# A change to a kernel

A Trainium2 kernel in Tile. Each change is traced through the code before it is run; then its result is given, and at the end why.

## The inputs

From the reference program:

~~~python
D_MODEL = 1024
BATCH = 1
SEQ = 256
DEPTH = 2
GRID_W = 64
CTX_LEN = 256
EPS = 1e-6
MLA_HEADS = 8
Q_LORA = 256
KV_LORA = 128
QK_NOPE = 64
QK_ROPE = 32
V_HEAD = 64
QK_HEAD = QK_NOPE + QK_ROPE
ROPE_BASE = 10000.0
Q_BLOCK = 128
FNET_GROUPS = 4
FNET_GROUP_DIM = 64
FNET_C = FNET_GROUPS * FNET_GROUP_DIM
CONV_C = 256
CONV_W = 31
N_BRANCH = 3
PEER_HEADS = 8
N_KEYS = 128
N_EXPERTS = N_KEYS * N_KEYS
D_KEY = 128
PEER_TOPK = 16
PEER_CHUNK = 128
KV_IN = KV_LORA + QK_ROPE
REST_SPLITS = [Q_LORA, Q_LORA + FNET_C, Q_LORA + FNET_C + 2 * CONV_C]
IN_COLS = KV_IN + Q_LORA + FNET_C + 2 * CONV_C + N_BRANCH * D_MODEL
HEAD_DIM = 64
N_HEADS = D_MODEL // HEAD_DIM
SWA_Q_HEADS = N_HEADS // 2
SWA_KV_HEADS = max(1, SWA_Q_HEADS // 4)
MOBA_HEADS = N_HEADS - SWA_Q_HEADS
SWA_WIDTH = SWA_Q_HEADS * HEAD_DIM
SWA_KV_WIDTH = SWA_KV_HEADS * HEAD_DIM
MOBA_WIDTH = MOBA_HEADS * HEAD_DIM
MIX_WIDTH = SWA_WIDTH + MOBA_WIDTH
SWA_WINDOW = 128
SWA_BLOCK = 128
MOBA_BLOCK = 256
def setup_inputs(seed=0):
    out = dict(first_inputs(seed))
    for name, value in second_inputs(seed + 1).items():
        if name != "x":
            out[name + "_2"] = value
    return out
def setup_inputs(seed=0):
    import zlib
    import numpy as np
    out = dict(_drawn_inputs(seed))
    spreads = {}
    factors = {'ctx': 3.669,
     'g_norm1': 6.839,
     'g_ckv': 8.0,
     'g_cq': 8.0,
     'g_qn': 8.0,
     'g_kn': 8.0,
     'b_dw': 6.181,
     'g_cln': 8.0,
     'b_cln': 8.0,
     'g_norm2': 4.405,
     'ada_b_2': 8.919,
     'mix_b_in_2': 20.298,
     'attn_sinks_2': 18.407,
     'group_gain_2': 22.096,
     'norm_pre_2': 6.517,
     'norm_post_2': 7.055}
    for name, (base, spread) in spreads.items():
        noise = np.random.default_rng([zlib.crc32(name.encode()), seed]).standard_normal(out[name].shape)
        drawn = base * np.exp(spread * noise) if base else spread * noise
        out[name] = __import__('jax').numpy.asarray(drawn.astype(out[name].dtype))
    for name, factor in factors.items():
        out[name] = (out[name] * factor).astype(out[name].dtype)
    return out
~~~

## The kernel

This version passes the check below. Parts that the changes do not touch are left out, as marked.

~~~python
import math
from contextlib import ExitStack
import numpy as np
import concourse.bass as bass
import concourse.bacc as bacc
import concourse.tile as tile
from concourse import mybir
from concourse.bass_utils import run_bass_kernel_spmd
F32 = mybir.dt.float32
F32R = mybir.dt.float32r
U32 = mybir.dt.uint32
I32 = mybir.dt.int32
AF = mybir.ActivationFunctionType
OP = mybir.AluOpType
AX = mybir.AxisListType
PSUM = bass.MemoryType.PSUM
DRAM = bass.MemoryType.DRAM
P = 128
D = 1024
T = 256
L = 2
EPS = 1e-6
NH = 8
QKH = 96
DFF = 2816
NF = DFF // P
NEG = -1e30
LOW = -3.0e38
STAIR = [16 // (i + 1) for i in range(16)]
NCAND = sum(STAIR)
SHIFT = 383
def _layout(parts):
    off, o = {}, 0
    for name, n in parts:
        off[name] = (o, o + n)
        o += n
    return off, o
VOFF, NV = _layout(
# ... lines 39 to 47 left out
COFF, NC = _layout(
# ... lines 49 to 53 left out
NCR = COFF["cs"][0]
def _constants():
    c = np.zeros((P, NC), np.float32)
    def put(name, a):
        a = np.asarray(a, np.float32)
        c[: a.shape[0], COFF[name][0] : COFF[name][0] + a.shape[1]] = a
# ... lines 60 to 65 left out
    col = np.tile(np.arange(64, dtype=np.float32), rows)
# ... lines 67 to 69 left out
    sgn = np.tile(np.concatenate([-np.ones(8), np.ones(8)]), 2)
# ... lines 71 to 74 left out
    cs = np.zeros((P, 2, P))
# ... lines 76 to 80 left out
    at = 2 * np.pi * (np.outer(kt, kt) % T) / T
# ... lines 82 to 92 left out
    return c
def _blocks(w, cols=None):
    k, m = w.shape
    return w.reshape(k // P, P, m // P, P).transpose(2, 1, 0, 3)
def _pieces(w):
    k, m = w.shape
    return np.ascontiguousarray(
        w.reshape(k // P, P, m // P, P).transpose(2, 0, 1, 3).reshape(-1, 8, P, P).transpose(0, 2, 1, 3)
    )
def _col(v):
    return np.asarray(v).reshape(-1, P).T
def prepare(i):
# ... lines 105 to 110 left out
    def put(name, v):
        vecs[:, VOFF[name][0] : VOFF[name][1]] = v
    sel = {}
    q = np.arange(160, 416)
    zf = np.arange(416, 672)
    za, zgt = np.arange(672, 928), np.arange(928, 1184)
    zg = np.arange(1184, 4256)
    wincols = np.concatenate([np.arange(128), q, zf, zgt, za, zg])
    kcol = np.arange(512, 640).reshape(2, 64)
    mixcols = np.concatenate(
        [np.arange(512), kcol[0], kcol[0], kcol[1], kcol[1], np.arange(640, 768), np.arange(768, 1280),
         np.arange(1280, 1792), np.arange(1792, 2304)]
    )
    for l in range(L):
# ... lines 125 to 138 left out
    a["vecs"] = vecs
    def mod(w):
        n = w.shape[1] // 512
        w = w.reshape(2, 4, P, n, 2, T).transpose(3, 4, 0, 2, 1, 5)
        return np.ascontiguousarray(w).reshape(n * 4, P, 8, P)
# ... lines 144 to 174 left out
    a["wmi"] = np.concatenate([_pieces(i["mix_w_in_2"][l][:, mixcols]) for l in range(L)])
    a["wmo"] = np.concatenate([_pieces(i["mix_w_out_2"][l]) for l in range(L)])
    a["gqk"] = np.stack([i["g_qn"], i["g_kn"]], axis=1)
    a["sinks"] = i["attn_sinks_2"]
    a["relb"] = i["rel_bias_2"]
    return {k: np.ascontiguousarray(v) for k, v in a.items()}
def interleave(main, filler, ratio):
    owed = 0.0
    for cost in main:
        owed += cost * ratio
        while owed > 0:
            c = next(filler, None)
            if c is None:
                owed = -1e18
                break
            owed -= c
class Kernel:
    def __init__(self, tc, A, out, ctx, stop=None):
        self.tc, self.nc, self.A, self.out, self.ctx, self.stop = tc, tc.nc, A, out, ctx, stop
        self.n = 0
        self.filler = iter(())
    def fill(self, n):
        for _ in range(n):
            next(self.filler, None)
    def uid(self, s):
        self.n += 1
        return f"{s}_{self.n}"
    def pool(self, name, bufs=1, **k):
        return self.tc.tile_pool(name=name, bufs=bufs, reuse_waits="tile", **k)
    def t(self, pool, shape, tag, dt=F32, bufs=None):
        return pool.tile(shape, dt, name=self.uid(tag), tag=tag, bufs=bufs)
    def ps(self, tag):
        return self.t(self.psum, [P, 512], tag, bufs=self.psb[tag])
    def v(self, name):
        a, b = VOFF[name]
        return self.vecs[:, a:b]
    def c(self, name):
        a, b = COFF[name]
        return self.consts[:, a:b]
    def cload(self, tile_, name, n=1):
        a = COFF[name][0]
        self.nc.sync.dma_start(tile_, self.A["consts"][:, a : a + tile_.shape[1]])
    def setup(self):
        nc, A = self.nc, self.A
        e = self.ctx.enter_context
        self.cp = e(self.pool("cp"))
        self.wp = e(self.pool("wp"))
        self.sm = e(self.pool("sm"))
        self.psum = e(self.pool("psum", space=PSUM))
        self.dram = e(self.pool("dram", space=DRAM))
        self.psb = {"mm": 3, "sc": 2, "tr": 1, "nm": 1, "ad": 1}
        cp = self.cp
        self.consts = self.t(cp, [P, NCR], "consts")
        self.vecs = self.t(cp, [P, NV], "vecs")
        ct = self.t(cp, [P, 8, 3], "ct")
        nc.sync.dma_start(ct, A["ct"])
        nc.sync.dma_start(self.consts, A["consts"][:, 0:NCR])
# ... lines 232 to 239 left out
        nc.scalar.activation(th, ct, AF.Tanh, scale=0.5)
# ... lines 241 to 248 left out
        self.mod1 = [self.t(cp, [P, 48, 2], f"mod1_{l}") for l in range(L)]
        self.mod2 = [self.t(cp, [P, 72, 1], f"mod2_{l}") for l in range(L)]
    def split(self, src, h, l):
        self.nc.scalar.activation(h, src, AF.Copy)
        self.nc.vector.tensor_sub(l, src, h.bitcast(F32))
    def raw(self, ap):
        r = self.t(self.wp, [P, 8, P], "raw", bufs=5)
        self.nc.sync.dma_start(r, ap)
        return r
    def piece(self, ap):
        r = self.raw(ap)
        h = self.t(self.wp, [P, 8, P], "wh", F32R, bufs=2)
        l = self.t(self.wp, [P, 8, P], "wl", F32R, bufs=2)
        self.split(r, h, l)
        return h, l
    def stream(self, name, first):
        state = {}
        def get(blk):
            p = blk // 8
            if state.get("p") != p:
                state["p"], state["t"] = p, self.piece(self.A[name][first + p])
            h, l = state["t"]
            return h[:, blk % 8], l[:, blk % 8]
        return get
    def mm3(self, out, wh, wl, xh, xl, start, stop):
        mm = self.nc.tensor.matmul
        mm(out, wh, xh, start=start, stop=False)
        mm(out, wh, xl, start=False, stop=False)
        mm(out, wl, xh, start=False, stop=stop)
    def linear(self, get, nk, ms, rhs, evac, n=T):
        for m in ms:
            blocks = [get(m * nk + k) if nk != 8 else None for k in range(0)]
            pss = [self.ps("mm") for _ in rhs]
            for k in range(nk):
                wh, wl = get(m * nk + k)
                for ps, (xh, xl) in zip(pss, rhs):
                    self.mm3(ps[:, :n], wh, wl, xh(k), xl(k), k == 0, k == nk - 1)
            evac(m, *[ps[:, :n] for ps in pss])
    def adaln(self, name, first, groups, mod, cpad, bias, ns):
        nc = self.nc
        for g in groups:
            pm = self.ps("ad")
# ... lines 291 to 303 left out
            pt = self.ps("ad")
# ... lines 305 to 317 left out
            yield 1.0
    def gains(self, mod, s, g, gv, tag):
        o = self.t(self.sm, [P, 8], tag)
        self.nc.vector.scalar_tensor_tensor(o, mod[:, 8 * g : 8 * g + 8, s], 1.0, gv, op0=OP.add, op1=OP.mult)
        return o
    def sumsq_begin(self):
        return {"ps": self.ps("nm"), "n": 0}
    def sumsq_add(self, st, ap, last):
        nc = self.nc
        sq = self.t(self.sm, [P, T], "sq", bufs=3)
        nc.scalar.activation(sq, ap, AF.Square)
        nc.tensor.matmul(st["ps"][:, :T], self.ones, sq, start=st["n"] == 0, stop=last)
        st["n"] += 1
    def rstd_of(self, ps, n):
# ... lines 332 to 338 left out
            )
        r = self.t(self.sm, [P, 2], "dgr", bufs=2)
        nc.gpsimd.tensor_tensor(r, dg, self.nhalf[:, 0:2], op=OP.pow)
        dm = self.t(self.sm, [P, 2, P], "dm", bufs=2)
        for i in range(2):
            nc.vector.tensor_scalar(dm[:, i, :], self.ident, r[:, i : i + 1], math.sqrt(n), op0=OP.mult, op1=OP.mult)
        rb = self.ps("nm")
        for i in range(2):
            nc.tensor.matmul(rb[:, i * P : (i + 1) * P], self.ones, dm[:, i, :], start=True, stop=True)
        return rb[:, :T]
    def rms(self, aps, n):
        st = self.sumsq_begin()
        for j, ap in enumerate(aps):
            self.sumsq_add(st, ap, j == len(aps) - 1)
        return self.rstd_of(st["ps"][:, :T], n)
    def scaled_split(self, x, rb, a, sh, h, l):
        nc = self.nc
        u = self.t(self.sm, [P, T], "nu", bufs=3)
        nc.vector.scalar_tensor_tensor(u, x, a, rb, op0=OP.mult, op1=OP.mult)
        if sh is None:
            nc.scalar.activation(h, u, AF.Copy)
            nc.vector.tensor_sub(l, u, h.bitcast(F32))
        else:
            nc.scalar.activation(h, u, AF.Identity, bias=sh)
            nc.vector.scalar_tensor_tensor(l, u, sh, h.bitcast(F32), op0=OP.add, op1=OP.subtract)
    def norm_mod(self, cols, a, sh, h, l):
        x = [self.xt[:, d, cols] for d in range(8)]
        rb = self.rms(x, D)
        for d in range(8):
            self.scaled_split(x[d], rb, a[:, d : d + 1], sh[:, d : d + 1], h(d), l(d))
    def qk_norm(self, pool, t, nh, ssq_extra=None):
        pass
    def rope(self, z, tt, pool, shape3):
        nc = self.nc
        n = shape3
# ... lines 374 to 385 left out
        nc.vector.tensor_tensor(z, z, tmp, op=OP.add)
    def transpose_heads(self, src, dst, rows):
        nc = self.nc
        for h0 in (0, 4):
            pt = self.ps("tr")
            for j in range(4):
                nc.tensor.transpose(pt[:rows, j * P : (j + 1) * P], src[:, h0 + j, :], self.ident)
            src_v = pt[:rows, :].rearrange("p (a b) -> p a b", a=4)
            if h0 == 0:
                nc.scalar.activation(dst(h0), src_v, AF.Copy)
            else:
                nc.vector.tensor_copy(dst(h0), src_v)
    def kv_part(self, l, st):
        nc, mp = self.nc, self.mp
        ckv, krT = st["ckv"], st["krT"]
        wukv = self.t(self.wp, [P, 8, P], "raw", bufs=5).rearrange("p a b -> p (a b)")
        nc.sync.dma_start(wukv, self.A["wukv"][l])
        rb = self.rms([ckv], 128)
        cn = ckv
        nc.vector.scalar_tensor_tensor(cn, ckv, self.v(f"gckv{l}"), rb, op0=OP.mult, op1=OP.mult)
        for tt in range(2):
            tile_i = 2 * st["s"] + tt
            kr = self.t(mp, [P, 1, 32], "kr", bufs=2)
            pt = self.ps("tr")
            nc.tensor.transpose(pt[:, 0:32], krT[:, tt * P : (tt + 1) * P], self.ident[:32, :32])
            nc.scalar.activation(kr[:, 0, :], pt[:, 0:32], AF.Copy)
            ssr = self.t(mp, [P, 2], "ssr", bufs=2)
            j32 = self.t(mp, [P, 32], "j32", bufs=1)
            nc.vector.scalar_tensor_tensor(
                j32, kr[:, 0, :], 1.0, kr[:, 0, :], op0=OP.mult, op1=OP.mult, accum_out=ssr[:, 0:1]
            )
            nc.vector.tensor_tensor(kr[:, 0, :], kr[:, 0, :], self.gqk[:, 1, 64:96], op=OP.mult)
            if st["s"] == 0:
                self.rope(kr, tt, mp, 1)
            kt = self.t(mp, [P, 8, QKH], "kt", bufs=1)
            sq = self.t(mp, [P, 4, T], "w4", bufs=2).rearrange("p a b -> p (a b)")[:, 0:512].rearrange("p (h c) -> p h c", h=8)
            for half in range(2):
                pk = self.ps("sc")
                nc.tensor.matmul(
                    pk, cn[:, tt * P : (tt + 1) * P], wukv[:, half * 512 : half * 512 + 512], start=True, stop=True
                )
                pv = pk.rearrange("p (h c) -> p h c", h=4)
                hh = slice(4 * half, 4 * half + 4)
                nc.scalar.activation(self.vsb[:, tile_i, hh, :], pv[:, :, 64:128], AF.Copy)
                nc.scalar.activation(sq[:, hh, :], pv[:, :, 0:64], AF.Square)
                nc.vector.tensor_copy(kt[:, hh, 0:64], pv[:, :, 0:64])
            ss = self.t(mp, [P, 8], "ss", bufs=2)
            nc.vector.tensor_reduce(ss, sq, axis=AX.X, op=OP.add)
            nc.vector.tensor_scalar(ss, ss, ssr[:, 0:1], 1.0 / QKH, op0=OP.add, op1=OP.mult)
            nc.gpsimd.tensor_scalar(ss, ss, EPS, None, op0=OP.add)
            rk = self.t(mp, [P, 8], "rk", bufs=2)
            nc.gpsimd.tensor_tensor(rk, ss, self.nhalf[:, 0:8], op=OP.pow)
            nc.vector.tensor_tensor(
                kt[:, :, 0:64], kt[:, :, 0:64], rk.unsqueeze(2).to_broadcast([P, 8, 64]), op=OP.mult
            )
            nc.vector.tensor_tensor(
                kt[:, :, 0:64], kt[:, :, 0:64], self.gqk[:, 1, 0:64].unsqueeze(1).to_broadcast([P, 8, 64]), op=OP.mult
            )
            nc.vector.tensor_tensor(
                kt[:, :, 64:96], kr.to_broadcast([P, 8, 32]), rk.unsqueeze(2).to_broadcast([P, 8, 32]), op=OP.mult
            )
            self.transpose_heads(kt, lambda h0: self.kT[:QKH, h0 : h0 + 4, tile_i * P : (tile_i + 1) * P], QKH)
    def q_part(self, l, st):
        nc, mp = self.nc, self.mp
        cq = st["cq"]
        rb = self.rms([cq[:, 0], cq[:, 1]], 256)
# ... lines 452 to 466 left out
                pq = self.ps("sc")
# ... lines 468 to 486 left out
        return qT
    def attention(self, l, st):
        nc, mp = self.nc, self.mp
        qT = self.q_part(l, st)
        kts = [0, 1, 2, 3] if st["s"] == 0 else [2, 3]
        nk = len(kts) * P
        k0 = kts[0] * P
        scale = QKH ** -0.5
        aoh = self.t(mp, [P, 4, T], "aoh", F32R, bufs=1)
        aol = self.t(mp, [P, 4, T], "aol", F32R, bufs=1)
        st["ao"] = (aoh, aol)
        yield 6.0
        for hp in range(4):
            po = self.ps("nm")
            for h in (2 * hp, 2 * hp + 1):
                o0 = 64 * (h % 2)
                for qt in range(2):
                    sc = self.ps("sc")
                    nc.tensor.matmul(
                        sc[:, :nk], qT[:QKH, h, qt * P : (qt + 1) * P], self.kT[:QKH, h, k0 : k0 + nk], start=True, stop=True
                    )
                    p = self.softmax(mp, sc[:, :nk], nk, scale)
                    pt = self.ps("tr")
                    for j in range(len(kts)):
                        nc.tensor.transpose(pt[:, j * P : (j + 1) * P], p[:, j * P : (j + 1) * P], self.ident)
                    pT = self.t(mp, [P, 4, P], "pT", bufs=2)
                    nc.scalar.activation(pT.rearrange("p a b -> p (a b)")[:, :nk], pt[:, :nk], AF.Copy)
                    for j, kt in enumerate(kts):
                        nc.tensor.matmul(
                            po[o0 : o0 + 64, qt * P : (qt + 1) * P], self.vsb[:, kt, h, :], pT[:, j, :],
                            start=j == 0, stop=j == len(kts) - 1,
                        )
                    yield 2.0
            nc.scalar.activation(aoh[:, hp], po[:, :T], AF.Copy)
            nc.vector.tensor_sub(aol[:, hp], po[:, :T], aoh[:, hp].bitcast(F32))
    def softmax(self, pool, sc, nk, scale):
        nc = self.nc
        mx = self.t(self.sm, [P, 4], "mx", bufs=4)
        nc.vector.reduce_max(mx[:, 0:1], sc, axis=AX.X)
        nc.vector.tensor_scalar(mx[:, 1:2], mx[:, 0:1], -scale, None, op0=OP.mult)
        p = self.t(pool, [P, 512], "p", bufs=2)
        nc.scalar.activation(p[:, :nk], sc, AF.Exp, bias=mx[:, 1:2], scale=scale, accum_out=mx[:, 2:3])
        nc.vector.reciprocal(mx[:, 3:4], mx[:, 2:3])
        nc.vector.tensor_scalar(p[:, :nk], p[:, :nk], mx[:, 3:4], None, op0=OP.mult)
        return p
    def fnet(self, l, st):
        nc, mp = self.nc, self.mp
        zf = st["zf"]
        cs = self.t(mp, [P, T], "cs", bufs=1)
        self.cload(cs, "cs")
        ctn = self.t(mp, [P, 4, T], "w4", bufs=2)
        self.cload(ctn.rearrange("p a b -> p (a b)"), "ct")
        ab = self.t(mp, [P, 4, T], "w4", bufs=2).rearrange("p (a b) c -> p a b c", a=2)
        for cc in range(2):
            for tt in range(2):
                pz = self.ps("sc")
                nc.tensor.matmul(pz[:, :T], zf[:, cc, tt * P : (tt + 1) * P], cs, start=True, stop=True)
                nc.scalar.activation(ab[:, tt, cc, :], pz[:, :T], AF.Copy)
        fh = self.t(mp, [P, 2, T], "fh", F32R, bufs=1)
        fl = self.t(mp, [P, 2, T], "fl", F32R, bufs=1)
        st["f"] = (fh, fl)
        for cc in range(2):
            pf = self.ps("sc")
            for tt in range(2):
                for j in range(2):
                    nc.tensor.matmul(
                        pf[:, :T], ab[:, tt, cc, j * P : (j + 1) * P], ctn[:, 2 * j + tt, :],
                        start=tt == 0 and j == 0, stop=tt == 1 and j == 1,
                    )
            nc.scalar.activation(fh[:, cc], pf[:, :T], AF.Copy)
            nc.vector.tensor_sub(fl[:, cc], pf[:, :T], fh[:, cc].bitcast(F32))
        yield 8.0
    def conv(self, l, st):
        nc, mp = self.nc, self.mp
        u = st["u"]
        w = self.v(f"wdw{l}")
        acc = self.t(mp, [P, 4, T], "w4", bufs=2)[:, 0:2]
        for cc in range(2):
            nc.vector.tensor_scalar(
                acc[:, cc], u[:, cc, 0:T], w[:, cc * 31 : cc * 31 + 1], self.v(f"bdw{l}")[:, cc : cc + 1],
                op0=OP.mult, op1=OP.add,
            )
        for k in range(1, 31):
            for cc in range(2):
                nc.vector.scalar_tensor_tensor(
                    acc[:, cc], u[:, cc, k : k + T], w[:, cc * 31 + k : cc * 31 + k + 1], acc[:, cc],
                    op0=OP.mult, op1=OP.add,
                )
            yield 0.7
        pm = self.ps("nm")
        for cc in range(2):
            nc.tensor.matmul(pm[:, :T], self.ones, acc[:, cc], start=cc == 0, stop=cc == 1)
        for cc in range(2):
            nc.vector.scalar_tensor_tensor(
                acc[:, cc], pm[:, :T], -1.0 / 256, acc[:, cc], op0=OP.mult, op1=OP.add
            )
        rb = self.rms([acc[:, 0], acc[:, 1]], 256)
        vh = self.t(mp, [P, 2, T], "vh", F32R, bufs=1)
        vl = self.t(mp, [P, 2, T], "vl", F32R, bufs=1)
        st["v"] = (vh, vl)
        for cc in range(2):
            g, b = self.v(f"gcln{l}")[:, cc : cc + 1], self.v(f"bcln{l}")[:, cc : cc + 1]
            y = self.t(self.sm, [P, T], "nu", bufs=3)
            nc.vector.scalar_tensor_tensor(y, acc[:, cc], g, rb, op0=OP.mult, op1=OP.mult)
            nc.vector.tensor_scalar(y, y, b, None, op0=OP.add)
            th = self.t(self.sm, [P, T], "sq", bufs=3)
            nc.scalar.activation(th, y, AF.Tanh, scale=0.5)
            nc.vector.scalar_tensor_tensor(y, th, 1.0, y, op0=OP.add, op1=OP.mult)
            nc.scalar.activation(vh[:, cc], y, AF.Copy, scale=0.5)
            nc.vector.scalar_tensor_tensor(
                vl[:, cc], y, 0.5, vh[:, cc].bitcast(F32), op0=OP.mult, op1=OP.subtract
            )
        yield 4.0
    def mixer(self, l):
        nc = self.nc
        with ExitStack() as es:
            mp = self.mp = es.enter_context(self.pool(f"mp{l}"))
            self.gqk = self.t(mp, [P, 2, QKH], "gqk")
            nc.sync.dma_start(
                self.gqk.rearrange("p a b -> p (a b)"), self.A["gqk"][l].rearrange("a b -> (a b)").partition_broadcast(P)
            )
            self.kT = self.t(mp, [P, 8, 512], "kT")
            self.vsb = self.t(mp, [P, 4, 8, 64], "vsb")
            for s in (1, 0):
                self.mixer_stream(l, s)
    def mixer_stream(self, l, s):
        nc, mp = self.nc, self.mp
        st = {"s": s}
        cols = slice(s * T, s * T + T)
        mod = self.mod1[l]
        a = self.gains(mod, s, 1, self.v(f"g1{l}"), f"ga{s}")
        h = self.t(mp, [P, 2, 8, T], "hs", F32R, bufs=2)
        self.norm_mod(cols, a, mod[:, 0:8, s], lambda d: h[:, 0, d], lambda d: h[:, 1, d])
        rhs = (lambda k: h[:, 0, k], lambda k: h[:, 1, k])
        st["ckv"] = self.t(mp, [P, T], "ckv", bufs=1)
        st["krT"] = self.t(mp, [32, T], "krT", bufs=1)
        win = self.stream("win", 33 * l)
        def e0(m, ps):
            nc.scalar.activation(st["ckv"], ps, AF.Copy)
        self.linear(win, 8, [0], [rhs], e0)
        kr = self.t(self.wp, [P, 8, P], "raw", bufs=5)[:, :, 0:32]
        nc.sync.dma_start(kr, self.A["wkr"][l])
        krh = self.t(self.wp, [P, 8, P], "wh", F32R, bufs=2)[:, :, 0:32]
        krl = self.t(self.wp, [P, 8, P], "wl", F32R, bufs=2)[:, :, 0:32]
        self.split(kr, krh, krl)
        pk = self.ps("mm")
        for k in range(8):
            self.mm3(pk[:32, :T], krh[:, k], krl[:, k], rhs[0](k), rhs[1](k), k == 0, k == 7)
        nc.scalar.activation(st["krT"], pk[:32, :T], AF.Copy)
        self.kv_part(l, st)
        if l == 1 and s == 1:
            return
        cq = st["cq"] = self.t(mp, [P, 2, T], "cq", bufs=1)
        zf = st["zf"] = self.t(mp, [P, 2, T], "zf", bufs=1)
        u = st["u"] = self.t(mp, [P, 2, T + 30], "u", bufs=1)
        nc.gpsimd.memset(u[:, :, 0:15], 0.0)
        nc.gpsimd.memset(u[:, :, T + 15 : T + 30], 0.0)
        tg = self.t(mp, [P, 4, T], "w4", bufs=2)[:, 0:2]
        def e1(m, ps):
            j = (m - 1) % 2
            if m < 3:
                nc.scalar.activation(cq[:, j], ps, AF.Copy)
            elif m < 5:
                nc.scalar.activation(zf[:, j], ps, AF.Copy)
            elif m < 7:
                nc.scalar.activation(tg[:, j], ps, AF.Tanh, scale=0.5)
                nc.vector.tensor_scalar(tg[:, j], tg[:, j], 0.5, 0.5, op0=OP.mult, op1=OP.add)
            else:
                nc.vector.tensor_tensor(u[:, j, 15 : 15 + T], ps, tg[:, j], op=OP.mult)
        self.linear(win, 8, range(1, 9), [rhs], e1)
        zg = self.t(mp, [P, 24, T], "zg", bufs=1)
        def e2(m, ps):
            nc.scalar.activation(zg[:, m - 9], ps, AF.Tanh, scale=0.5)
        def zgen():
            for m in range(9, 33):
                self.linear(win, 8, [m], [rhs], e2)
                self.fill(2)
                yield 2.6
        def chain():
            cg = self.conv(l, st)
            yield from self.fnet(l, st)
            for c in self.attention(l, st):
                yield c
                for _ in range(2):
                    yield next(cg, 0.0)
            yield from cg
        z = zgen()
        interleave(chain(), z, 1.0)
        for _ in z:
            pass
        m = self.t(mp, [P, 2, 8, T], "hs", F32R, bufs=2)
        wb = self.stream("wb", 8 * l)
        for d in range(8):
            acc = None
            for b, (act, k0, nk) in enumerate(((st["ao"], 0, 4), (st["f"], 4, 2), (st["v"], 6, 2))):
                ps = self.ps("mm")[:, :T]
                for k in range(nk):
                    wh, wl = wb(d * 8 + k0 + k)
                    self.mm3(ps, wh, wl, act[0][:, k], act[1][:, k], k == 0, k == nk - 1)
                t = self.t(self.sm, [P, T], "nu" if b == 0 else "sq", bufs=3)
                nc.vector.scalar_tensor_tensor(t, zg[:, b * 8 + d], 1.0, ps, op0=OP.add, op1=OP.mult)
                if acc is None:
                    acc = t
                else:
                    nc.vector.tensor_tensor(acc, acc, t, op=OP.add)
            nc.scalar.activation(m[:, 0, d], acc, AF.Copy, scale=0.5)
            nc.vector.scalar_tensor_tensor(
                m[:, 1, d], acc, 0.5, m[:, 0, d].bitcast(F32), op0=OP.mult, op1=OP.subtract
            )
        wo = self.stream("wout", 8 * l)
        def e3(d, ps):
            nc.vector.scalar_tensor_tensor(
                self.xt[:, d, cols], ps, mod[:, 16 + d, s : s + 1], self.xt[:, d, cols], op0=OP.mult, op1=OP.add
            )
        self.linear(wo, 8, range(8), [(lambda k: m[:, 0, k], lambda k: m[:, 1, k])], e3)
    def topk(self, l, tt, tp, qT, sk, gd):
        nc = self.nc
        cols = slice(tt * P, (tt + 1) * P)
        s = self.t(tp, [P, 16, P], "s", bufs=1)
        for hp in range(4):
            ps = self.ps("sc")
            for j in range(2):
                nc.tensor.matmul(
# ... lines 710 to 787 left out
        pt = self.ps("sc")
# ... lines 789 to 799 left out
                pg = self.ps("sc")
# ... lines 801 to 816 left out
    def peer(self, l, budget):
        nc, A = self.nc, self.A
        nt = 512 if l == 0 else T
        ns = nt // T
        mod = self.mod1[l]
        gd = self.t(self.dram, [nt // 32, P, P, 32], f"gd{l}")
        ad = self.t(self.dram, [32, P, 4, nt], f"ad{l}")
        with ExitStack() as es:
            pp = es.enter_context(self.pool(f"pp{l}"))
            h2h = self.t(pp, [P, 8, nt], "h2h", F32R)
            h2l = self.t(pp, [P, 8, nt], "h2l", F32R)
            with self.pool(f"tp{l}") as tp:
                sk = self.t(tp, [P, 8, 256], "sk")
                nc.sync.dma_start(sk, A["sk"][l])
                for s in range(ns):
                    a = self.gains(mod, s, 4, self.v(f"g2{l}"), f"ga{s}")
                    cols = slice(s * T, s * T + T)
                    self.norm_mod(cols, a, mod[:, 24:32, s], lambda d: h2h[:, d, cols], lambda d: h2l[:, d, cols])
                rhs = (lambda k: h2h[:, k], lambda k: h2l[:, k])
                qT = self.t(tp, [P, 8, nt], "qT")
                def eq(m, ps):
                    nc.scalar.activation(qT[:, m], ps, AF.Copy)
                self.linear(self.stream("wqry", 8 * l), 8, range(8), [rhs], eq, n=nt)
                ust = self.stream("ut", P * l)
                def ublock(pool, b0):
                    a4 = self.t(pool, [P, 4, nt], "a4", bufs=2)
                    for j in range(4):
                        def eu(m, ps, j=j):
                            nc.scalar.activation(a4[:, j], ps, AF.Gelu_apprx_tanh)
                        self.linear(ust, 8, [b0 + j], [rhs], eu, n=nt)
                        yield a4
                def tk():
                    for tt in range(nt // P):
                        yield from self.topk(l, tt, tp, qT, sk, gd)
                tg = tk()
                done = False
                nb = 0
                while not done and nb < 32:
                    for a4 in ublock(tp, 4 * nb):
                        owed = budget
                        while owed > 0:
                            c = next(tg, None)
                            if c is None:
                                done = True
                                break
                            owed -= c
# ... lines 863 to 867 left out
            with self.pool(f"vp{l}") as vp:
                def prep(b):
                    g4 = self.t(vp, [P, nt // 32, 4, 32], "g4", bufs=2)
                    nc.sync.dma_start(
                        g4.rearrange("a t b c -> a t (b c)"), gd[:, :, 4 * b : 4 * b + 4, :].rearrange("t a b c -> a t (b c)")
                    )
                    wh = self.t(vp, [P, 4, nt], "w4h", F32R, bufs=2)
                    wl = self.t(vp, [P, 4, nt], "w4l", F32R, bufs=2)
                    if b < nb:
                        a4 = self.t(vp, [P, 4, nt], "a4", bufs=2)
                        nc.sync.dma_start(a4, ad[b])
                        src = [a4] * 4
                    else:
                        src = ublock(vp, 4 * b)
                    for j, a4 in enumerate(src):
                        av = a4[:, j].rearrange("a (t c) -> a t c", c=32)
                        nc.vector.tensor_tensor(av, av, g4[:, :, j, :], op=OP.mult)
                        self.split(a4[:, j], wh[:, j], wl[:, j])
                    return wh, wl
                def ev(d, ps):
                    for s in range(ns):
                        cols = slice(s * T, s * T + T)
                        nc.vector.scalar_tensor_tensor(
                            self.xt[:, d, cols], ps[:, cols], mod[:, 40 + d, s : s + 1], self.xt[:, d, cols],
                            op0=OP.mult, op1=OP.add,
                        )
                    if d % 2 == 1:
                        self.fill(1)
                nxt = prep(0)
                for b in range(32):
                    wh, wl = nxt
                    if b + 1 < 32:
                        nxt = prep(b + 1)
                    self.linear(
                        self.stream("vt", (l * 32 + b) * 4), 4, range(8),
                        [(lambda k: wh[:, k], lambda k: wl[:, k])], ev, n=nt,
                    )
    def pre(self, l, j, pool):
        mod = self.mod2[l]
        a = self.gains(mod, 0, 3 * j + 1, self.v(f"npre{l}")[:, 8 * j : 8 * j + 8], "ga0")
        h = self.t(pool, [P, 2, 8, T], "h", F32R, bufs=1)
        self.norm_mod(slice(0, T), a, mod[:, 24 * j : 24 * j + 8, 0], lambda d: h[:, 0, d], lambda d: h[:, 1, d])
        return (lambda k: h[:, 0, k], lambda k: h[:, 1, k])
    def post(self, l, j, y, st, half):
        nc = self.nc
        g = self.t(self.sm, [P, 8], "gp")
        nc.vector.scalar_tensor_tensor(
            g, self.mod2[l][:, 24 * j + 16 : 24 * j + 24, 0], 0.5 if half else 1.0,
            self.v(f"npost{l}")[:, 8 * j : 8 * j + 8], op0=OP.mult, op1=OP.mult,
        )
        rb = self.rstd_of(st["ps"][:, :T], D)
        for d in range(8):
            u = self.t(self.sm, [P, T], "nu", bufs=3)
            nc.vector.scalar_tensor_tensor(u, y[:, d], g[:, d : d + 1], rb, op0=OP.mult, op1=OP.mult)
            nc.vector.tensor_tensor(self.xt[:, d, 0:T], self.xt[:, d, 0:T], u, op=OP.add)
    def ffn(self, l, j):
        nc = self.nc
        with self.pool(f"fp{l}{j}") as fp:
            rhs = self.pre(l, 2 * j, fp)
            ah = self.t(fp, [P, NF, T], "ah", F32R)
            al = self.t(fp, [P, NF, T], "al", F32R)
            gu = self.stream("wgu", (2 * l + j) * 2 * NF)
            sg = {}
            def e(m, ps):
                if m % 2 == 0:
                    sg["t"] = self.t(fp, [P, T], "sg", bufs=2)
                    nc.scalar.activation(sg["t"], ps, AF.Silu)
                else:
                    t, k = sg["t"], m // 2
                    nc.vector.tensor_tensor(t, ps, t, op=OP.mult)
                    nc.scalar.activation(ah[:, k], t, AF.Copy)
                    nc.vector.tensor_sub(al[:, k], t, ah[:, k].bitcast(F32))
                if m % 2:
                    self.fill(1)
            self.linear(gu, 8, range(2 * NF), [rhs], e)
            y = self.t(fp, [P, 8, T], "y")
            st = self.sumsq_begin()
            def e2(d, ps):
                nc.vector.tensor_copy(y[:, d], ps)
                self.sumsq_add(st, ps, d == 7)
            self.linear(
                self.stream("wdn", (2 * l + j) * NF), NF, range(8), [(lambda k: ah[:, k], lambda k: al[:, k])], e2
            )
            self.post(l, 2 * j, y, st, True)
    def bias_tables(self, bp):
        nc = self.nc
        rb = self.t(bp, [P, 16], "relb")
        nc.vector.memset(rb, 0.0)
        nc.sync.dma_start(rb[0:32, :], self.A["relb"])
        nc.vector.memset(rb[32:33, :], NEG)
        tab = self.t(bp, [P, 16, T], "tab")
        dd = self.t(self.dram, [16, P * SHIFT], "dd")
        for g, nm in ((0, "ohs"), (1, "ohm")):
            pb = self.ps("sc")
            oh = self.t(bp, [P, 384], "oh", bufs=2)
            self.cload(oh, nm)
            nc.tensor.matmul(pb[:8, :384], rb[:, 8 * g : 8 * g + 8], oh, start=True, stop=True)
            vv = self.t(bp, [8, 384], f"bv{g}")
            nc.scalar.activation(vv, pb[:8, :384], AF.Copy)
            nc.gpsimd.dma_start(
                dd[8 * g : 8 * g + 8].rearrange("h (p w) -> h p w", w=SHIFT),
                vv[:, 0:SHIFT].unsqueeze(1).to_broadcast([8, P, SHIFT]),
            )
        for h in range(16):
            nc.sync.dma_start(
                tab[:, h, :], dd[h][127 : 127 + P * (SHIFT - 1)].rearrange("(p w) -> p w", w=SHIFT - 1)[:, 0:T]
            )
        self.tab = tab
        self.kbd = self.t(bp, [P, 6, 2, T], "kbd")
        nc.gpsimd.memset(self.kbd, 0.0)
    def mixer2(self, l):
        nc = self.nc
        with self.pool(f"xp{l}") as xp:
            sink = self.t(xp, [P, 8], "sink")
            nc.sync.dma_start(sink, self.A["sinks"][l].partition_broadcast(P))
            rhs = self.pre(l, 1, xp)
            bin_ = self.v(f"bin{l}")
            qT = self.t(xp, [P, 8, T], "qT2")
            vT = self.t(xp, [P, 5, T], "vT2")
            vs = self.t(xp, [P, 2, 5, P], "vs2")
            def e(m, ps):
                b = bin_[:, m : m + 1]
                if m < 4 or 7 <= m < 11:
                    nc.scalar.activation(qT[:, m if m < 4 else m - 3], ps, AF.Identity, bias=b)
                elif m < 6 or 11 <= m < 15:
                    c = m - 4 if m < 6 else m - 9
                    for j in range(2):
                        sl = slice(64 * j, 64 * j + 64)
                        nc.vector.tensor_scalar(self.kbd[sl, c, j, :], ps[sl, :], b[sl, :], None, op0=OP.add)
                else:
                    c = 0 if m == 6 else m - 14
                    nc.scalar.activation(vT[:, c], ps, AF.Identity, bias=b)
                    pt = self.ps("tr")
                    for tt in range(2):
                        nc.tensor.transpose(pt[:, tt * P : (tt + 1) * P], vT[:, c, tt * P : (tt + 1) * P], self.ident)
                    nc.vector.tensor_copy(vs[:, :, c, :], pt[:, :T].rearrange("p (a b) -> p a b", a=2))
# ... lines 1004 to 1012 left out
                    po = self.ps("mm")
                    for qt in range(2):
                        nk = P if qt == 0 else T
                        sc = self.ps("sc")
# ... lines 1017 to 1043 left out
                        pt = self.ps("tr")
# ... lines 1045 to 1069 left out
            st2 = self.sumsq_begin()
            def e2(d, ps):
                nc.vector.tensor_copy(y[:, d], ps)
                self.sumsq_add(st2, ps, d == 7)
            self.linear(self.stream("wmo", 8 * l), 8, range(8), [(lambda k: yh[:, k], lambda k: yl[:, k])], e2)
            self.post(l, 1, y, st2, False)
    def dump(self):
        for d in range(8):
            self.nc.sync.dma_start(self.out[:, d], self.xt[:, d, 0 : self.out.shape[2]])
    def run(self):
        self.setup()
        def m0(groups):
            return self.adaln("wmod", 0, groups, self.mod1[0], self.cpad[0], self.v("b_mod0"), 2)
        for _ in m0([2, 3, 0, 1]):
            pass
        self.filler = m0(range(4, 12))
        self.mixer(0)
        for _ in self.filler:
            pass
        if self.stop == "mix0":
            return self.dump()
        def fill(l):
            if l == 0:
                yield from self.adaln("wmod", 12, range(12), self.mod1[1], self.cpad[0], self.v("b_mod1"), 2)
            yield from self.adaln("ada", 18 * l, range(18), self.mod2[l], self.cpad[1], self.v(f"ada_b{l}"), 1)
        self.filler = fill(0)
        self.peer(0, 3.7)
        for _ in self.filler:
# ... lines 1098 to 1101 left out
        if self.stop == "mix1":
            return self.dump()
        self.peer(1, 1.5)
        if self.stop == "peer1":
            return self.dump()
        with self.pool("bp") as bp:
            self.bias_tables(bp)
            self.filler = fill(1)
            for l in range(L):
                self.ffn(l, 0)
                self.mixer2(l)
                self.ffn(l, 1)
                for _ in self.filler:
                    pass
        self.dump()
def build(arrays, stop=None):
    nc = bacc.Bacc("TRN2", target_bir_lowering=False, num_devices=1)
    A = {
        n: nc.dram_tensor(f"in_{n}", a.shape, mybir.dt.from_np(a.dtype), kind="ExternalInput").ap()
        for n, a in arrays.items()
    }
    out = nc.dram_tensor("out_0", (P, 8, T if stop is None else 512), F32, kind="ExternalOutput").ap()
    with tile.TileContext(nc) as tc, ExitStack() as ctx:
        Kernel(tc, A, out, ctx, stop).run()
    return nc
def kernel(**inputs):
    arrays = prepare(inputs)
    nc = build(arrays)
    r = run_bass_kernel_spmd(nc, [{f"in_{n}": a for n, a in arrays.items()}], core_ids=[0])
    y = np.asarray(r.results[0]["out_0"])
    return np.ascontiguousarray(y.transpose(2, 1, 0).reshape(1, T, D))
~~~

## The check

Each version is built for the chip and then run in the instruction-level simulator with its race detector on. The run must end, and the outputs must be finite and agree with the reference within bounds. A version can fail by a data race, a semaphore race, a deadlock, NaN or inf, wrong values, a read of memory that it has not written, or a refusal by the build. The simulator fills memory that was never written with NaN and refuses most reads of bytes that still belong to an earlier tile. Tile gives a tile its slot at its first write; tiles of one tag take their slots in the order in which the code first writes them, while other ready work may be reordered; a deadlock over slots is found when the kernel is built.

## Change 1, to the kernel above

~~~diff
--- before.py
+++ after.py
@@ -1,5 +1,5 @@
 import math
-from contextlib import ExitStack
+from contextlib import ExitStack, contextmanager
 import numpy as np
 import concourse.bass as bass
 import concourse.bacc as bacc
@@ -114,7 +114,7 @@
     q = np.arange(160, 416)
     zf = np.arange(416, 672)
     za, zgt = np.arange(672, 928), np.arange(928, 1184)
-    zg = np.arange(1184, 4256)
+    zg = np.arange(1184, 4256).reshape(3, 8, P).transpose(1, 0, 2).reshape(-1)
     wincols = np.concatenate([np.arange(128), q, zf, zgt, za, zg])
     kcol = np.arange(512, 640).reshape(2, 64)
     mixcols = np.concatenate(
@@ -178,7 +178,7 @@
     a["sinks"] = i["attn_sinks_2"]
     a["relb"] = i["rel_bias_2"]
     return {k: np.ascontiguousarray(v) for k, v in a.items()}
-def interleave(main, filler, ratio):
+def interleave(main, filler, ratio, drain=False):
     owed = 0.0
     for cost in main:
         owed += cost * ratio
@@ -188,6 +188,9 @@
                 owed = -1e18
                 break
             owed -= c
+    if drain:
+        for _ in filler:
+            pass
 class Kernel:
     def __init__(self, tc, A, out, ctx, stop=None):
         self.tc, self.nc, self.A, self.out, self.ctx, self.stop = tc, tc.nc, A, out, ctx, stop
@@ -204,7 +207,14 @@
     def t(self, pool, shape, tag, dt=F32, bufs=None):
         return pool.tile(shape, dt, name=self.uid(tag), tag=tag, bufs=bufs)
     def ps(self, tag):
+        if tag == "ad":
+            return self.t(self.psum0, [P, 512], tag, bufs=1)
         return self.t(self.psum, [P, 512], tag, bufs=self.psb[tag])
+    @contextmanager
+    def banks(self, **psb):
+        with self.pool(self.uid("psum"), space=PSUM) as self.psum:
+            self.psb = psb
+            yield
     def v(self, name):
         a, b = VOFF[name]
         return self.vecs[:, a:b]
@@ -220,9 +230,8 @@
         self.cp = e(self.pool("cp"))
         self.wp = e(self.pool("wp"))
         self.sm = e(self.pool("sm"))
-        self.psum = e(self.pool("psum", space=PSUM))
+        self.psum0 = e(self.pool("psum0", space=PSUM))
         self.dram = e(self.pool("dram", space=DRAM))
-        self.psb = {"mm": 3, "sc": 2, "tr": 1, "nm": 1, "ad": 1}
         cp = self.cp
         self.consts = self.t(cp, [P, NCR], "consts")
         self.vecs = self.t(cp, [P, NV], "vecs")
@@ -342,7 +351,7 @@
         dm = self.t(self.sm, [P, 2, P], "dm", bufs=2)
         for i in range(2):
             nc.vector.tensor_scalar(dm[:, i, :], self.ident, r[:, i : i + 1], math.sqrt(n), op0=OP.mult, op1=OP.mult)
-        rb = self.ps("nm")
+        rb = self.ps("sc")
         for i in range(2):
             nc.tensor.matmul(rb[:, i * P : (i + 1) * P], self.ones, dm[:, i, :], start=True, stop=True)
         return rb[:, :T]
@@ -532,7 +541,7 @@
     def fnet(self, l, st):
         nc, mp = self.nc, self.mp
         zf = st["zf"]
-        cs = self.t(mp, [P, T], "cs", bufs=1)
+        cs = self.t(mp, [P, 512], "p", bufs=2)[:, 0:T]
         self.cload(cs, "cs")
         ctn = self.t(mp, [P, 4, T], "w4", bufs=2)
         self.cload(ctn.rearrange("p a b -> p (a b)"), "ct")
@@ -560,7 +569,7 @@
         nc, mp = self.nc, self.mp
         u = st["u"]
         w = self.v(f"wdw{l}")
-        acc = self.t(mp, [P, 4, T], "w4", bufs=2)[:, 0:2]
+        acc = self.t(mp, [P, 2, T], "cacc", bufs=1)
         for cc in range(2):
             nc.vector.tensor_scalar(
                 acc[:, cc], u[:, cc, 0:T], w[:, cc * 31 : cc * 31 + 1], self.v(f"bdw{l}")[:, cc : cc + 1],
@@ -600,6 +609,7 @@
     def mixer(self, l):
         nc = self.nc
         with ExitStack() as es:
+            es.enter_context(self.banks(mm=2, sc=2, tr=2, nm=1))
             mp = self.mp = es.enter_context(self.pool(f"mp{l}"))
             self.gqk = self.t(mp, [P, 2, QKH], "gqk")
             nc.sync.dma_start(
@@ -607,20 +617,30 @@
             )
             self.kT = self.t(mp, [P, 8, 512], "kT")
             self.vsb = self.t(mp, [P, 4, 8, 64], "vsb")
-            for s in (1, 0):
-                self.mixer_stream(l, s)
-    def mixer_stream(self, l, s):
+            sc, sx = {"s": 1}, {"s": 0}
+            self.mix_in(l, sc, l == 0)
+            if l == 0:
+                interleave(self.mix_chain(l, sc), self.mix_gate(l, sc), 1.0, drain=True)
+            self.mix_in(l, sx, True)
+            def rest():
+                if l == 0:
+                    yield from self.mix_out(l, sc)
+                yield from self.mix_gate(l, sx)
+            interleave(self.mix_chain(l, sx), rest(), 1.4 if l == 0 else 1.0, drain=True)
+            for _ in self.mix_out(l, sx):
+                pass
+    def mix_in(self, l, st, full):
         nc, mp = self.nc, self.mp
-        st = {"s": s}
+        s = st["s"]
         cols = slice(s * T, s * T + T)
         mod = self.mod1[l]
         a = self.gains(mod, s, 1, self.v(f"g1{l}"), f"ga{s}")
         h = self.t(mp, [P, 2, 8, T], "hs", F32R, bufs=2)
         self.norm_mod(cols, a, mod[:, 0:8, s], lambda d: h[:, 0, d], lambda d: h[:, 1, d])
-        rhs = (lambda k: h[:, 0, k], lambda k: h[:, 1, k])
+        rhs = st["rhs"] = (lambda k: h[:, 0, k], lambda k: h[:, 1, k])
         st["ckv"] = self.t(mp, [P, T], "ckv", bufs=1)
         st["krT"] = self.t(mp, [32, T], "krT", bufs=1)
-        win = self.stream("win", 33 * l)
+        win = st["win"] = self.stream("win", 33 * l)
         def e0(m, ps):
             nc.scalar.activation(st["ckv"], ps, AF.Copy)
         self.linear(win, 8, [0], [rhs], e0)
@@ -634,7 +654,7 @@
             self.mm3(pk[:32, :T], krh[:, k], krl[:, k], rhs[0](k), rhs[1](k), k == 0, k == 7)
         nc.scalar.activation(st["krT"], pk[:32, :T], AF.Copy)
         self.kv_part(l, st)
-        if l == 1 and s == 1:
+        if not full:
             return
         cq = st["cq"] = self.t(mp, [P, 2, T], "cq", bufs=1)
         zf = st["zf"] = self.t(mp, [P, 2, T], "zf", bufs=1)
@@ -654,26 +674,29 @@
             else:
                 nc.vector.tensor_tensor(u[:, j, 15 : 15 + T], ps, tg[:, j], op=OP.mult)
         self.linear(win, 8, range(1, 9), [rhs], e1)
-        zg = self.t(mp, [P, 24, T], "zg", bufs=1)
+    def mix_gate(self, l, st):
+        st["zg"] = {}
         def e2(m, ps):
-            nc.scalar.activation(zg[:, m - 9], ps, AF.Tanh, scale=0.5)
-        def zgen():
-            for m in range(9, 33):
-                self.linear(win, 8, [m], [rhs], e2)
-                self.fill(2)
-                yield 2.6
-        def chain():
-            cg = self.conv(l, st)
-            yield from self.fnet(l, st)
-            for c in self.attention(l, st):
-                yield c
-                for _ in range(2):
-                    yield next(cg, 0.0)
-            yield from cg
-        z = zgen()
-        interleave(chain(), z, 1.0)
-        for _ in z:
-            pass
+            z = st["zg"][m - 9] = self.t(self.mp, [P, T], "zg", bufs=24)
+            self.nc.scalar.activation(z, ps, AF.Tanh, scale=0.5)
+        for m in range(9, 33):
+            self.linear(st["win"], 8, [m], [st["rhs"]], e2)
+            self.fill(2)
+            yield 2.6
+    def mix_chain(self, l, st):
+        cg, taps = self.conv(l, st), 30
+        yield from self.fnet(l, st)
+        for c in self.attention(l, st):
+            yield c
+            for _ in range(min(2, taps)):
+                taps -= 1
+                yield next(cg)
+        yield from cg
+    def mix_out(self, l, st):
+        nc, mp = self.nc, self.mp
+        s = st["s"]
+        cols = slice(s * T, s * T + T)
+        mod = self.mod1[l]
         m = self.t(mp, [P, 2, 8, T], "hs", F32R, bufs=2)
         wb = self.stream("wb", 8 * l)
         for d in range(8):
@@ -684,7 +707,7 @@
                     wh, wl = wb(d * 8 + k0 + k)
                     self.mm3(ps, wh, wl, act[0][:, k], act[1][:, k], k == 0, k == nk - 1)
                 t = self.t(self.sm, [P, T], "nu" if b == 0 else "sq", bufs=3)
-                nc.vector.scalar_tensor_tensor(t, zg[:, b * 8 + d], 1.0, ps, op0=OP.add, op1=OP.mult)
+                nc.vector.scalar_tensor_tensor(t, st["zg"][3 * d + b], 1.0, ps, op0=OP.add, op1=OP.mult)
                 if acc is None:
                     acc = t
                 else:
@@ -693,12 +716,15 @@
             nc.vector.scalar_tensor_tensor(
                 m[:, 1, d], acc, 0.5, m[:, 0, d].bitcast(F32), op0=OP.mult, op1=OP.subtract
             )
+            yield 2.6
         wo = self.stream("wout", 8 * l)
         def e3(d, ps):
             nc.vector.scalar_tensor_tensor(
                 self.xt[:, d, cols], ps, mod[:, 16 + d, s : s + 1], self.xt[:, d, cols], op0=OP.mult, op1=OP.add
             )
-        self.linear(wo, 8, range(8), [(lambda k: m[:, 0, k], lambda k: m[:, 1, k])], e3)
+        for d in range(8):
+            self.linear(wo, 8, [d], [(lambda k: m[:, 0, k], lambda k: m[:, 1, k])], e3)
+            yield 2.6
     def topk(self, l, tt, tp, qT, sk, gd):
         nc = self.nc
         cols = slice(tt * P, (tt + 1) * P)
@@ -822,6 +848,7 @@
         gd = self.t(self.dram, [nt // 32, P, P, 32], f"gd{l}")
         ad = self.t(self.dram, [32, P, 4, nt], f"ad{l}")
         with ExitStack() as es:
+            es.enter_context(self.banks(mm=3, sc=3, nm=1))
             pp = es.enter_context(self.pool(f"pp{l}"))
             h2h = self.t(pp, [P, 8, nt], "h2h", F32R)
             h2l = self.t(pp, [P, 8, nt], "h2l", F32R)
@@ -838,8 +865,8 @@
                     nc.scalar.activation(qT[:, m], ps, AF.Copy)
                 self.linear(self.stream("wqry", 8 * l), 8, range(8), [rhs], eq, n=nt)
                 ust = self.stream("ut", P * l)
-                def ublock(pool, b0):
-                    a4 = self.t(pool, [P, 4, nt], "a4", bufs=2)
+                def ublock(b0):
+                    a4 = self.t(pp, [P, 4, nt], "a4", bufs=2)
                     for j in range(4):
                         def eu(m, ps, j=j):
                             nc.scalar.activation(a4[:, j], ps, AF.Gelu_apprx_tanh)
@@ -852,7 +879,7 @@
                 done = False
                 nb = 0
                 while not done and nb < 32:
-                    for a4 in ublock(tp, 4 * nb):
+                    for a4 in ublock(4 * nb):
                         owed = budget
                         while owed > 0:
                             c = next(tg, None)
@@ -874,11 +901,11 @@
                     wh = self.t(vp, [P, 4, nt], "w4h", F32R, bufs=2)
                     wl = self.t(vp, [P, 4, nt], "w4l", F32R, bufs=2)
                     if b < nb:
-                        a4 = self.t(vp, [P, 4, nt], "a4", bufs=2)
+                        a4 = self.t(pp, [P, 4, nt], "a4", bufs=2)
                         nc.sync.dma_start(a4, ad[b])
                         src = [a4] * 4
                     else:
-                        src = ublock(vp, 4 * b)
+                        src = ublock(4 * b)
                     for j, a4 in enumerate(src):
                         av = a4[:, j].rearrange("a (t c) -> a t c", c=32)
                         nc.vector.tensor_tensor(av, av, g4[:, :, j, :], op=OP.mult)
@@ -893,11 +920,14 @@
                         )
                     if d % 2 == 1:
                         self.fill(1)
-                nxt = prep(0)
-                for b in range(32):
+                order = list(range(32))
+                if nb < 32:
+                    order = [nb] + order[:nb] + order[nb + 1 :]
+                nxt = prep(order[0])
+                for i, b in enumerate(order):
                     wh, wl = nxt
-                    if b + 1 < 32:
-                        nxt = prep(b + 1)
+                    if i + 1 < 32:
+                        nxt = prep(order[i + 1])
                     self.linear(
                         self.stream("vt", (l * 32 + b) * 4), 4, range(8),
                         [(lambda k: wh[:, k], lambda k: wl[:, k])], ev, n=nt,
@@ -922,7 +952,7 @@
             nc.vector.tensor_tensor(self.xt[:, d, 0:T], self.xt[:, d, 0:T], u, op=OP.add)
     def ffn(self, l, j):
         nc = self.nc
-        with self.pool(f"fp{l}{j}") as fp:
+        with self.banks(mm=4, sc=2, nm=1), self.pool(f"fp{l}{j}") as fp:
             rhs = self.pre(l, 2 * j, fp)
             ah = self.t(fp, [P, NF, T], "ah", F32R)
             al = self.t(fp, [P, NF, T], "al", F32R)
@@ -977,7 +1007,7 @@
         nc.gpsimd.memset(self.kbd, 0.0)
     def mixer2(self, l):
         nc = self.nc
-        with self.pool(f"xp{l}") as xp:
+        with self.banks(mm=2, sc=2, tr=2, nm=1), self.pool(f"xp{l}") as xp:
             sink = self.t(xp, [P, 8], "sink")
             nc.sync.dma_start(sink, self.A["sinks"][l].partition_broadcast(P))
             rhs = self.pre(l, 1, xp)
@@ -1105,7 +1135,8 @@
         if self.stop == "peer1":
             return self.dump()
         with self.pool("bp") as bp:
-            self.bias_tables(bp)
+            with self.banks(sc=2):
+                self.bias_tables(bp)
             self.filler = fill(1)
             for l in range(L):
                 self.ffn(l, 0)
~~~

### Trace

1. Hunks in order.
 - The import gains `contextmanager`.
 - `prepare`: the `zg` columns are permuted by `reshape(3, 8, P).transpose(1, 0, 2)`.
 - `interleave` gains `drain`.
 - `ps` sends tag `ad` to `psum0`. `banks` opens a PSUM pool per phase. `setup` drops `psum` and `psb`.
 - `rstd_of`: `rb` moves from tag `nm` to `sc`.
 - `fnet`: `cs` becomes a slice of a `p` tile. `conv`: `acc` moves from `w4` to a new `cacc`, one slot.
 - `mixer` splits into `mix_in`, `mix_gate`, `mix_chain`, `mix_out`. `zg` becomes 24 tiles, and `mix_out` of stream 1 runs beside `mix_chain` of stream 0.
 - `peer`: `a4` moves to `pp`, and the block order changes. `ffn` and `mixer2` open banks, and `run` opens them around `bias_tables`.

2. Do the permuted columns match the gate index? The old block for branch b and chunk d was b*8+d. The transpose places it at 3*d+b, and `mix_out` reads `st["zg"][3 * d + b]`. Trips: d=0, b=0..2 gives 0, 1, 2; d=4, b=1 gives 13; d=7, b=2 gives 23. `mix_gate` stores key m-9, so 0..23. The win column count is 128+256+256+256+256+3072 = 4224, which is 33 blocks. Every key is written before it is read because the gate generators are drained.

3. Do the banks fit? The Trainium skill's PSUM page gives eight 2 KiB banks per partition, and [P, 512] fp32 fills one. `psum0` holds 1. Mixer: 1+2+2+2+1 = 8. Peer: 1+3+3+1 = 8. FFN: 1+4+2+1 = 8. Mixer2: 1+2+2+2+1 = 8. Bias: 1+2 = 3. Each nested pool closes before the next opens.

4. Could a missing tag or closed pool be used? Peer has no `tr`, and the printed `topk` lines use only `sc`; the other lines are left out. FFN uses `mm`, `nm`, `sc`. `adaln`, also run by the filler outside any banks, uses `ad` in its printed lines, and that resolves to `psum0`, open for the whole kernel. Nothing printed in `setup` calls `ps`.

5. Can `rb` in `sc` starve? In `kv_part`, `rb` is consumed by the `cn` write before `pk` is taken. In `conv`'s tail it takes one of two `sc` slots after all attention scores. In `post`, the sum stays in `nm` and `rb` takes `sc`. The source and `rb` are now in different tags, which only loosens the old single `nm` slot.

6. Does `conv` meet `po` in the lone `nm` bank? `conv` yields 30 times, for k=1..30, before `pm = self.ps("nm")`. Attention yields 1+4*4 = 17 times, so 15 of them take two taps, and `min(2, taps)` then gives zero. The tail runs only in `yield from cg`, after attention's last `po` has been evacuated in code order. `pm` is read by two DVE operations and released before the `rms` sum takes `nm`.

7. Tile `hs`, two slots, l=0. Writes come in the order h(stream 1), h(stream 0), m(stream 1), m(stream 0). The third needs h(stream 1) free; its last readers are in `mix_gate(l, sc)`, drained before `mix_in(l, sx, True)`. The fourth needs another slot: h(stream 0)'s gate is drained first. No cycle here. For l=1, stream 1 stops at `if not full`, and only three tiles are written.

8. Tile `zg`, 24 slots: stream 1 fills 24. In `rest()`, `mix_out(l, sc)` reads all of them before `mix_gate(l, sx)` writes the 25th.

9. The activations of stream 1 outlive the start of stream 0. Does `fh`, `bufs=1`, trap itself? `mix_chain(l, sx)` runs `fnet` wholly before its first yield, and it writes the second `fh` while `mix_out(l, sc)` has not yet been traced. The old `fh` is read at b=1 for each d. The second `fh` has to wait for those reads, although they come later in the code. Data is safe, since the slot comes at the first write and release follows every accessor. A cycle is the question.

10. Follow the costs at ratio 1.4. `fnet` yields 8.0, so 11.2 is owed; five steps of 2.6 leave -1.8, tracing d=0..4. Then `q_part` runs, and attention yields 6.0: -1.8+8.4 = 6.6, three steps, d=5, 6, 7. All reads of the old `f` are traced here. What do those steps need? `mm` banks, `raw`/`wh`/`wl`, `nu`, `sq`, and `m`. The blocked writes hold `pf` for cc=0 and 1, which are both `sc` slots. `mix_out` takes no `sc`, so d=0..4 can go ahead.

11. d=5..7 follow `q_part` in tag order. `q_part`'s `rb` is the third `sc` tile and is stuck behind `pf`. Its two `sq` tiles need only `cq` and the `nm` sum, so they clear without `rb`. If the omitted lines first-wrote a `nu`, `wh` or `wl` tile that depends on `rb`, d=5 would queue behind it and a cycle would close. Those lines are left out. The parallel `kv_part` normalises in place and loads weights by DMA into `raw`, which do not wait on `rb`. With five `raw` slots, some loads held there leave others turning. No printed line closes a cycle.

12. The other single-slot tiles: `aoh` of stream 0 is first written after four more attention yields, past d=7. `vh` is written at `conv`'s tail, later still. `cq`, `zf`, `u`, `ckv`, `krT` and `cacc` of stream 1 are finished when its chain is drained, before `mix_in` of stream 0.

13. `xt`: `mix_out(l, sc)` writes columns 256..511, while stream 0 reads 0..255. The modulation columns 16..23 come from filler groups 4 and 5; `mix_gate(l, sc)` calls the filler 48 times before `mix_out` is traced. They are written under the same `mod1[0]`.

14. `cs` as `p[:, 0:T]`: `cload` takes width 256 from the slice, the DMA writes all 256 columns, and the matmul reads just those. `p` has two slots and the earlier softmax tiles are finished. `cacc` is fully written for both cc by the first `tensor_scalar` before any tap. Growth is 2 KiB less 1 KiB; the total depends on omitted constants.

15. `peer`: `a4` in `pp` replaces the same tile in `tp` and `vp`, which never coexisted, so the sum is unchanged. Order with nb<32 is nb, 0..nb-1, nb+1..31: every block once. `prep(nb)` takes the `ublock` branch, and `b < nb` reads `ad[b]`; the store into `ad` lies in omitted lines. `vt` is indexed by b itself, and the sum into `xt` does not depend on order beyond rounding. `ust` keys on the piece number, so a reload follows any jump.

16. Weighing: values, banks, indices and slot orders close on printed lines. The riskiest access is the second `fh` write ahead of `mix_out(l, sc)`'s reads. It is closed by the cost arithmetic that places d=5..7 right after `q_part`, and by `mix_out` using `mm` and not `sc`; a hidden first write of a `nu` or `wh` tile in `q_part` that depends on `rb` would turn it into a deadlock at build. The forecast is a pass, with deadlock as the main alternative.

Verdict before the run: it passes the check (chance of passing: 64 in 100).

### Result

The version passed the check.

## Why change 1 passed

A near version deadlocked:

~~~text
DeadlockException: Deadlock detected!
Tile ga0_1056_5401 (needed by I-5402, InstTensorScalarPtr from kernel.py::328) is waiting for a slot of tag 'ga0' of pool 'sm' (bufs=1); all of that tag's slots are held by ga0_475_2311.
Tile wh_549_2569 (needed by I-2571, InstActivation from kernel.py::259) is waiting for a slot of tag 'wh' of pool 'wp' (bufs=2); all of that tag's slots are held by wh_503_2388, wh_506_2419.
Tile nm_455_2251 (needed by I-2252, InstMatmult from kernel.py::585) is waiting for a slot of tag 'nm' of pool 'psum' (bufs=1); all of that tag's slots are held by nm_429_2128.
[cut]
~~~

From that version to this one (the hunks that bear on the fault; 11 others are left out):

~~~diff
--- before.py
+++ after.py
@@ -682,10 +685,11 @@
             yield 2.6
     def mix_chain(self, l, st):
-        cg = self.conv(l, st)
+        cg, taps = self.conv(l, st), 30
         yield from self.fnet(l, st)
         for c in self.attention(l, st):
             yield c
-            for _ in range(2):
-                yield next(cg, 0.0)
+            for _ in range(min(2, taps)):
+                taps -= 1
+                yield next(cg)
         yield from cg
     def mix_out(self, l, st):
~~~

The easiest break is `conv`'s tail landing inside attention. `conv` yields 30 times; its 31st `next` runs `pm = self.ps("nm")`. Attention yields 1+16 = 17 times and holds `po` in the only `nm` slot through each `hp`.

Without a cap, two taps per yield put call 31 at yield 16, the third of four blocks of `hp` 3. The tail's `pm` then waits for `po`, and `po` waits for the fourth block. That block's score tile follows the tail's `rb` in tag `sc`; `rb` needs the sum built from `pm`. By the stated rule that tiles of one tag are first written in code order, the cycle closes.

The near version has that loop, `yield next(cg, 0.0)`. Its message has an `nm` tile of a matmul waiting on `nm_429_2128`; the message gives tile numbers and not variables, but the 25 numbers between 429 and 455 fit `po` of `hp` 3 and `pm`: three attention blocks and the last two gate steps, of five tiles each. The `wh` and `ga0` waits are likely consequences.

Here `taps` = 30 and `min(2, taps)` stop at k=30, so the tail runs in `yield from cg`, after `po` is evacuated. The old kernel also ran the tail early, but its `rb` used `nm`, so the fourth block's `sc` tile queued behind nothing from the tail.

On a chip. No chip run of this version is shown, and a pass in the simulator leaves that open.

The trace in hindsight. Step 6 decided it: 17 yields, 15 taking two taps, tail after the last evacuation; recounted and correct.

Step 5 is false in "which only loosens the old single nm slot": moving `rb` to `sc` also places `conv`'s tail in the order of attention's score tiles, the link that lets an uncapped tail close a cycle.

Step 11 rests on left-out `q_part` lines, and step 15 partly on left-out `peer` lines. The pass settles the `fh` doubt of steps 9 to 11 for this build: no slot cycle was found.

To carry over. When a change moves a PSUM tile to another tag and interleaves generators, count at which yield each generator's tail first takes a tile, and check whether a tile still held needs a later tile of the new tag.
